# A change to a kernel

A Trainium2 kernel in raw Bass. Each change is traced through the code before it is run; then its result is given, and at the end why.

## The inputs

From the reference program:

~~~python
D_MODEL = 1024
BATCH = 1
SEQ = 256
DEPTH = 1
MEM_LEN = 256
MLA_NOPE = 128
MLA_ROPE = 64
MLA_V = 128
MLA_HEADS = D_MODEL // MLA_V
MLA_KV_RANK = 256
GLA_HEADS = 4
GLA_DK = D_MODEL // 2 // GLA_HEADS
GLA_DV = D_MODEL // GLA_HEADS
GLA_GATE_RANK = 16
GLA_GATE_NORMALIZER = 16.0
GLA_CHUNK = 64
MEM_HEADS = 4
MEM_DQK = 64
MEM_DV = D_MODEL // MEM_HEADS
N_BRANCHES = 3
D_FF = 4 * D_MODEL
ATTN_BLOCK = 128
ROPE_THETA = 10000.0
EPS = 1e-6
IN_SPLITS = (
    MLA_HEADS * (MLA_NOPE + MLA_ROPE),
    MLA_KV_RANK,
    MLA_ROPE,
    GLA_HEADS * GLA_DK,
    GLA_HEADS * GLA_DK,
    GLA_HEADS * GLA_DV,
    GLA_GATE_RANK,
    GLA_HEADS * GLA_DV,
    MEM_HEADS * MEM_DQK,
    N_BRANCHES * D_MODEL,
)
D_IN = sum(IN_SPLITS)
SSM_WIDTH = D_MODEL
SSM_GROUP = 16
SSM_GROUPS = SSM_WIDTH // SSM_GROUP
SSM_STATE = 64
SSM_CHUNK = 128
DT_MIN = 1e-3
DT_MAX = 1e-1
HEAD_DIM = 64
HEADS_PER_GROUP = D_MODEL // 128
DILATED_GROUPS = ((128, 1), (512, 4), (2048, 16))
def setup_inputs(seed=0):
    out = dict(first_inputs(seed))
    for name, value in second_inputs(seed + 1).items():
        if name != "x":
            out[name + "_2"] = value
    return out
def setup_inputs(seed=0):
    import zlib
    import numpy as np
    out = dict(_drawn_inputs(seed))
    spreads = {}
    factors = {'g_mix': 4.056,
     'b_gate': 8.0,
     'g_ckv': 8.0,
     'g_q_nope': 8.0,
     'g_k_nope': 8.0,
     'g_q_rope': 8.0,
     'g_k_rope': 8.0,
     'b_gla_gate': 8.0,
     'g_gla_out': 8.0,
     'g_mem': 8.0,
     'g_q_mem': 8.0,
     'g_k_mem': 8.0,
     'g_ffn': 3.342,
     'norm_w_2': 8.0,
     'lam_re_2': 64.0,
     'lam_im_2': 64.0,
     'log_dt_2': 64.0,
     'b_re_2': 64.0,
     'b_im_2': 64.0,
     'c_re_2': 64.0,
     'c_im_2': 64.0,
     'q_norm_w_2': 8.0,
     'k_norm_w_2': 8.0}
    for name, (base, spread) in spreads.items():
        noise = np.random.default_rng([zlib.crc32(name.encode()), seed]).standard_normal(out[name].shape)
        drawn = base * np.exp(spread * noise) if base else spread * noise
        out[name] = __import__('jax').numpy.asarray(drawn.astype(out[name].dtype))
    for name, factor in factors.items():
        out[name] = (out[name] * factor).astype(out[name].dtype)
    return out
~~~

## The kernel

This version passes the check below. Parts that the changes do not touch are left out, as marked.

~~~python
from contextlib import ExitStack
import concourse.bass as bass
from concourse import mybir
import numpy as np
F32 = mybir.dt.float32
I32 = mybir.dt.int32
ACT = mybir.ActivationFunctionType
ALU = mybir.AluOpType
AX = mybir.AxisListType
P = 128
SEQ = 256
TT = SEQ // P
DM = 1024
KD = DM // P
EPS = 1e-6
# ... lines 16 to 18 left out
GH, GK, GV, GR = 4, 128, 256, 16
# ... lines 20 to 31 left out
ST = SG // 2
# ... lines 33 to 44 left out
RING = 3
# ... lines 46 to 51 left out
ROOT_BITS = float(0x5f3759df)
COLS = {}
for _name, _n in (("g_mix", 8), ("g_mem", 8), ("g_ffn", 8), ("norm_w_2", 8), ("g_ckv", 2), ("g_q_nope", 1),
                  ("g_k_nope", 1), ("b_gla_gate", 4), ("d_skip_2", 8)):
    COLS[_name] = (sum(n for _, n in COLS.values()), _n)
NCOLS = sum(n for _, n in COLS.values())
GAINS = (("g_q_rope", 64), ("g_k_rope", 64), ("g_q_mem", 64), ("g_k_mem", 64), ("g_gla_out", 256),
# ... lines 59 to 67 left out
RG, MV, UP = 3, 4, 5
RS = UP + 4
RA, GLU, SO, WP = RS + 1, RS + 2, RS + 3, RS + 4
NG = WP + 1
def jobs_table():
    def halves(g, c0, w="w_in"):
        return [(f"g{g}{'xy'[i]}", f"g{g}{'ab'[i]}", w, 512 * i, 512, c0, DM) for i in range(2)]
    out = [("ckv", "ckv", "w_in", 0, DM, C_CKV, RANK + ROPE)] + halves(0, C_GQ)
    out += [("ga", "ga", "w_in", 0, DM, C_GA, GR)] + halves(1, C_Q)
# ... lines 77 to 96 left out
    return out + halves(SO, 0, "w_ssm_out_2") + halves(WP, 0, "w_o_2")
JOBS = jobs_table()
JOB = {job[0]: n for n, job in enumerate(JOBS)}
OUTS = list(dict.fromkeys(job[1] for job in JOBS if job[1] != "down"))
GROUPS = [f"g{i}" for i in range(NG)]
ORDERS = {i: (1, 5, 2, 7, 3, 6, 4) for i in range(NG)}
ORDERS[UP] = ORDERS[WP] = (1, 2, 5, 7, 3, 6, 4)
# ... lines 104 to 109 left out
for _job in JOBS:
    _pair = next((x for x in BY_TOKENS if _job[0] in x), None)
# ... lines 112 to 117 left out
    elif _job[0] == _pair[0]:
        HALVES += [(_n, _t) for _t in range(2) for _n in _pair]
# ... lines 120 to 122 left out
STREAMED = [n for n, job in enumerate(JOBS) if job[2]]
GATES = (0, 1, 4, 5, 2, 3)
SEMAPHORES = {
    "x_in0": "first tile of x", "x_in1": "second tile of x", "mem_in": "the memory", "ident_in": "the identity",
    "rows_in": "parameters that become columns", "consts_in": "gains, positions and the gate's weight", "masks_in": "masks and levels",
    "bgate0": "bias of the even gates", "bgate1": "bias of the odd gates", "ssm_in": "state space parameters",
    "weights0": "weights in slot 0", "weights1": "weights in slot 1", "weights2": "weights in slot 2",
    "stored": "tiles of the result in DRAM",
    "half_done": "TensorE: halves of jobs", "taken_act": "ScalarE: outputs out of PSUM", "taken_dve": "outputs out of PSUM",
    "turned_ready": "TensorE: groups of transposes", "turned_taken": "ScalarE: groups of transposes out of PSUM",
    "score_ready": "TensorE: banks of scores, values or states", "score_taken": "those banks out of PSUM",
    "act_step": "ScalarE's own", "dve_step": "VectorE's own", "pool_step": "GpSimd's own",
    "group_product": "TensorE: products of the groups of seven, in order", "group_act": "ScalarE: Q1 and Q5 copied, first block out",
    "group_rows": "sums of a group's rows", "group_sums": "sums of a group's weights: T1, T3, T2, T4",
    "second_out": "blocks made of sums alone", "group_z": "Q5 less Q7 out of PSUM", "first_out": "Q6 and the second block out of PSUM", "last_out": "the third block out of PSUM",
    "one_ready": "the column of ones", "x_ss": "squares of a tile of x", "mem_ss": "squares of a tile of the memory",
    "x_rows": "normalised tiles of x", "mem_rows": "normalised tiles of the memory", "ckv_rows": "tiles of the latent",
    "kpe_rows": "rotated key, twice", "q_rows": "queries without rotation", "qpe_rows": "rotated queries",
    "k_rows": "keys without rotation", "m_rows": "memory attention's queries, then keys",
    "dqk_rows": "one group's queries or keys of the dilated attention",
    "angle": "reduced rotary angles", "rope_ready": "ScalarE: cosines and sines",
    "mla_scores": "heads", "mla_exp": "heads", "mem_scores": "heads", "mem_exp": "heads", "dil_scores": "heads",
    "dil_exp": "heads", "dil_norm": "heads whose probabilities are divided by their sum",
    "gate_ln": "ScalarE: ln(1 + exp(-|x|)) of the forget gates", "silu_sig": "ScalarE: sigmoids of a tile's output gates",
    "silu_done": "a tile's output gates times their sigmoids", "level_diff": "exponents of a level",
    "level_exp": "ScalarE: decays of a level", "level_ready": "decayed queries and keys of a level",
    "amat": "lanes of the products within a tile",
    "gate_in": "a tile of one of the last two gates, biased", "gate_sig": "ScalarE: sigmoids of a gate, or of its tile",
    "y_rows": "a tile's half of the gated sum", "residual": "a tile's half of x with a branch's output added",
    "ff_ready": "ScalarE: blocks of squared rows of the feed-forward", "rows_mixed": "a group's sums of squared rows",
    "weights_mixed": "a group's sums of weights, in two parts", "product": "TensorE: products of the last groups",
    "bexp_ready": "GpSimd: B spread over its group's channels", "dt_ready": "ScalarE: exp(log dt)",
    "theta": "angle and log of the modulus", "trig": "ScalarE: cosine, sine and modulus", "lane_rows": "lane parameters",
    "ab_ready": "halves of the step times B", "mixer_out": "gated linear attention's output, normalised", "c_zero": "GpSimd: C zeroed",
    "c_ready": "quarters of C times f", "ca_ready": "halves of that times the step",
    "m0_ready": "TensorE: B times C, by group", "m0_taken": "that product out of PSUM",
    "u_ready": "state space inputs, even and odd steps stacked", "u2_ready": "halves of those stacks",
    "h_ready": "halves of two tiles of states", "ssm_ready": "TensorE: tiles of state space outputs",
    "ssm_taken": "those tiles out of PSUM", "z_silu": "gates times their sigmoids",
    "gelu_z": "argument of the gelu's sigmoid", "gelu_sig": "ScalarE: that sigmoid", "gelu_ready": "halves of the gelu",
    "gates_ready": "ScalarE: sigmoids of both gates, attention's first", "glu_sig": "ScalarE: sigmoids of the glu's blocks",
    "yss": "blocks of the gated state space output",
    "m_sum": "a tile's half of the gated sum", "result": "a tile's half of the result",
}
def done(name, half):
    return HALVES.index((name, half)) + 1
def taken(name):
    own = {"wo0": ("residual", 3), "wo1": ("residual", 4),
           "gate2": ("gate_in", 3), "gate3": ("gate_in", 4)}
    for i, g in enumerate(GROUPS):
        own[g + "a"], own[g + "b"] = ("first_out", i + 1), ("last_out", i + 1)
    if name in own:
        return own[name]
    by_dve = name in BY_DVE
    return ("taken_dve" if by_dve else "taken_act",
            sum(o not in own and (o in BY_DVE) == by_dve for o in OUTS[:OUTS.index(name) + 1]))
def act_at(i, n):
    return 3 * i + n - max(i - SO, 0)
def product_at(i, q):
    return 7 * i + ORDERS[i].index(q) + 1
def squared_blocks(g):
    return 4 * (g // 2) + (3 if g % 2 else 4)
def build(nc, d, out):
    with ExitStack() as ctx:
        def sb(name, shape, dt=F32):
            return ctx.enter_context(nc.sbuf_tensor(name, shape, dt))
        sems = {name: ctx.enter_context(nc.semaphore(name)) for name in SEMAPHORES}
        def sem(name):
            return sems[name]
        ident = sb("ident", [P, P])
# ... lines 193 to 195 left out
        inv = sb("inv", [P, 40])
        ring = sb("ring", [P, RING, KD * 512])
        hT = sb("hT", [P, KD, SEQ])
        xres = sb("xres", [P, TT, DM])
        st = sb("stats", [P, 400])
        gains = sb("gains", [P, sum(w for _, w in GAINS)])
        rope = sb("rope", [P, 2, TT, 40])
        posi = sb("posi", [P, 2 * TT], I32)
# ... lines 204 to 207 left out
        gain, at = {}, 0
        for name, w in GAINS:
            gain[name] = gains[:, at:at + w]
# ... lines 211 to 235 left out
        ckv = a1(640)
# ... lines 237 to 244 left out
        r_gla = a1(2048); xn1 = r_gla
# ... lines 246 to 248 left out
        wgate = a1(512)
# ... lines 250 to 272 left out
        wmix = [[mixed(1024) for _ in range(3)] for _ in range(2)]
        rmix = [[mixed(256) for _ in range(4)] for _ in range(2)]
        assert mixed.at <= a2.at
        mixed_rows = arena[:, mixed.at - 2048:mixed.at]
        powers = [[a2(ST) for _ in range(2)] for _ in range(7)]
# ... lines 278 to 302 left out
        tail_t2 = {RS: m_tok, RA: sig_glu, GLU: m_tok, SO: arena[:, work_at:work_at + 2048], WP: arena[:, work_at + 4096:work_at + 6144]}
        rows_raw = arena[:, work_at + 6144:work_at + 8192]
        tail_rows = {RS: zs, RA: zs, GLU: rows_raw, SO: arena[:, work_at + 2048:work_at + 4096], WP: rows_raw}
        lam = {}
        for i, name in enumerate(("cos", "sin", "mag", "fre", "fim", "ere", "eim", "sq", "sq2", "are", "aim", "mag2")):
            lam[name] = lane[:, 32 * i:32 * i + 32]
        pair = [ctx.enter_context(nc.psum_tensor(f"pair{i}", [P, 1024], F32)) for i in range(2)]
        bank = {k: [ctx.enter_context(nc.psum_tensor(f"{k}{i}", [P, 512], F32)) for i in range(2)]
                for k in ("turned", "score")}
        m0_bank = bank["score"][0]
        first, second = (pair[OUTS.index(f"g{UP + 3}{x}") % 2] for x in "ab")
        product = {1: bank["turned"][0][:, :], 2: first[:, 0:512], 3: first[:, 512:1024], 4: bank["score"][1][:, :], 5: second[:, 0:512],
                   6: second[:, 512:1024], 7: bank["score"][0][:, :]}
        def quarters(g):
            r = hup[:, 1024 * g:1024 * g + 1024].rearrange("p (k t) -> p k t", t=SEQ)
            slot = STREAMED.index(JOB[f"down{g}"]) % RING
# ... lines 319 to 324 left out
        def group(i):
            a, b = (pair[OUTS.index(f"g{i}{x}") % 2] for x in "ab")
            h = {1: a[:, 0:512], 3: a[:, 512:1024], 2: b[:, 0:512], 4: b[:, 512:1024]}
            w = [ring[:, STREAMED.index(JOB[f"g{i}{x}"]) % RING, :].rearrange("p (k n) -> p k n", n=DM) for x in "xy"]
            b11, b12, b21, b22 = (x[:, :, 512 * n:512 * n + 512] for x in w for n in range(2))
            if i < RS:
                t2, t3 = (x.rearrange("p (k n) -> p k n", n=512) for x in ((sum_t2[i], sum_t3) if i < UP else (up_t2, up_t3)))
                if i in (RG, MV):
                    t3 = b12
                rows = sum_rows[i] if i < UP else up_rows
            else:
                t2, t3 = tail_t2[i].rearrange("p (k n) -> p k n", n=512), b12
                rows = tail_rows[i]
            s1, s3, s2, s4 = (rows[:, 512 * n:512 * n + 512].rearrange("p (k t) -> p k t", t=P) for n in range(4))
            x = {MV: memT, GLU: uT, SO: yssT}[i].rearrange("p (k t) -> p k t", t=SEQ) if i in (MV, GLU, SO) else hT
            a11, a12, a21, a22 = (x[:, k:k + 4, P * t:P * t + P] for t in range(2) for k in (0, 4))
            return h, (a11, a12, a21, a22), (b11, b12, b21, b22), (s1, s2, s3, s4), (t2, t3)
# ... lines 342 to 349 left out
            return [x3[:, t, 512 * n:512 * n + 512] for t in range(TT) for n in range(2)]
        def by_channels(x):
            x3 = x.rearrange("p (c t) -> p c t", t=SEQ)
            return [x3[:, 4 * n:4 * n + 4, P * t:P * t + P] for t in range(TT) for n in range(2)]
        def quarter_of_hidden(i, n):
            t, g = n // 2, 2 * (i - UP) + n % 2
            return hup[:, 1024 * g:1024 * g + 1024].rearrange("p (k t) -> p k t", t=SEQ)[:, :, P * t:P * t + P]
        block = ctx.enter_context(nc.Block())
        @block.sync
        def _(sp):
            def rows_of(names):
# ... lines 361 to 372 stand in the diff
                if n >= RING:
                    before = JOBS[STREAMED[n - RING]][0]
                    if before[:-1] in GROUPS:
                        sp.wait_ge(sem("group_product"), product_at(GROUPS.index(before[:-1]), 7 if before[-1] == "x" else 4))
                    else:
                        sp.wait_ge(sem("half_done"), done(before, 1))
# ... lines 379 to 389 stand in the diff
            def link(ins):
# ... lines 391 to 406 stand in the diff
                if n >= 2:
                    pool.wait_ge(sem("taken_dve"), taken(f"gate{GATES[n - 2]}")[1])
                pool.dma_start(bgate[:, 512 * (n % 2):512 * (n % 2) + 512],
                               d["b_gate"][:, 512 * i:512 * i + 512].to_broadcast([P, 512])).then_inc(sem(f"bgate{n % 2}"), 16)
            pool.wait_ge(sem("score_taken"), SCORES)
            bx = bexp.rearrange("p (i j s c) -> p i j s c", i=2, j=ST, s=2)
            for i, name in enumerate(("b_re_2", "b_im_2")):
                pool.dma_start(bnat[:, 512 * i:512 * i + 512].rearrange("p (j c) -> p j c", c=SP_),
                               d[name][0].rearrange("(j a) n c -> (a n) j c", a=2)).then_inc(sem("ssm_in"), 16)
            for i, name in enumerate(("c_re_2", "c_im_2")):
                for half in range(2):
                    pool.dma_start(cnat[:, 1024 * i:1024 * i + 1024].rearrange("p (j h n) -> p j h n", h=2, n=SN)[:, :, half, :],
# ... lines 419 to 432 left out
        def _(act):
            n_turn, count, squared = [0], [0], {}
            def link(ins):
                count[0] += 1
                ins.then_inc(sem("act_step"), 1)
                act.wait_ge(sem("act_step"), count[0])
            def arrived(name, half=1):
                act.wait_ge(sem("half_done"), done(LAST_JOB[name], half))
# ... lines 441 to 446 left out
            def turned(dst, n, scale=None, rows=P):
# ... lines 448 to 450 left out
                src = bank["turned"][i % 2][0:rows, 0:n]
                if scale is None:
                    act.activation(dst, src, ACT.Copy).then_inc(sem("turned_taken"), 1)
                else:
                    w = n // len(scale)
                    for k, s in enumerate(scale):
                        ins = act.activation(dst[:, w * k:w * k + w], src[:, w * k:w * k + w], ACT.Copy, scale=s)
                    ins.then_inc(sem("turned_taken"), 1)
            act.dma_start(ident[:, :], d["c_ident"]).then_inc(sem("ident_in"), 16)
# ... lines 460 to 462 left out
            def row_norm(t, src, lo, name, sink):
                act.activation(sink, src, ACT.Square, accum_out=st[:, 280 + lo // 2 + t:281 + lo // 2 + t]).then_inc(sem(name + "_ss"), 1)
                squared[name] = squared.get(name, 0) + 1
                act.wait_ge(sem(name + "_ss"), squared[name])
            def turned_rows(t, dst, gain_name=None, blocks=(0, 1)):
                for g in blocks:
# ... lines 469 to 471 left out
                    src = bank["turned"][i % 2][:, :].rearrange("p (k n) -> p k n", n=P)
                    if gain_name is None:
                        ins = act.activation(dst[:, 4 * g:4 * g + 4, P * t:P * t + P], src, ACT.Copy)
                    else:
                        for k in range(4):
                            ins = act.activation(dst[:, 4 * g + k, P * t:P * t + P], src[:, k, :], ACT.Copy,
# ... lines 478 to 480 left out
            def group_copy(i, q):
                act.wait_ge(sem("group_product"), product_at(i, q))
# ... lines 483 to 486 left out
                act.activation(temporaries(i)[q == 5], group(i)[0][1 if q == 1 else 3], ACT.Copy).then_inc(sem("group_act"), 1)
            def group_first(i, dst, scale=1.0):
                act.wait_ge(sem("group_product"), product_at(i, 2))
                src = group(i)[0][1]
                if len(dst.shape) == 3:
                    src = src.rearrange("p (c t) -> p c t", t=P)
                act.activation(dst, src, ACT.Relu if UP <= i < RS else ACT.Copy, scale=scale).then_inc(sem("group_act"), 1)
# ... lines 494 to 529 left out
            act.activation(aT[0:GR, :], p[0:GR, 0:SEQ], ACT.Copy).then_inc(sem("taken_act"), 1)
# ... lines 531 to 563 left out
            def exps(tag, n, parts):
                act.wait_ge(sem(tag + "_scores"), n + 1)
                for k, (a, w, t) in enumerate(parts):
                    s = (soft if tag != "dil" else dsoft)
                    half = (512 if tag != "dil" else 1152) * (n % 2)
# ... lines 569 to 599 left out
            def gate_sigmoid(n, half=None):
                g = gate_buf[:, 1024 * (n % 2):1024 * (n % 2) + 1024]
                if half is not None:
                    act.wait_ge(sem("gate_in"), 2 * half + n - 3)
# ... lines 604 to 742 left out
        def _(dve):
            count, n_score, own = [0], [0], {}
            def link(ins):
                count[0] += 1
                ins.then_inc(sem("dve_step"), 1)
                dve.wait_ge(sem("dve_step"), count[0])
            def step(ins):
                count[0] += 1
                ins.then_inc(sem("dve_step"), 1)
            def mark(ins, name):
                own[name] = own.get(name, 0) + 1
                ins.then_inc(sem(name), 1)
                dve.wait_ge(sem(name), own[name])
            def arrived(name, half=1):
                dve.wait_ge(sem("half_done"), done(LAST_JOB[name], half))
                return pair[OUTS.index(name) % 2]
            def scored():
# ... lines 760 to 762 left out
                return bank["score"][i % 2]
            def tt(o, a, b, op):
                return dve.tensor_tensor(o, a, b, op)
            def bc(x, shape):
                return x.to_broadcast(shape)
            def inverse_root(lo, n):
                v, y, a = st[:, lo:lo + n], st[:, lo + n:lo + 2 * n], st[:, 300:300 + n]
                link(dve.tensor_scalar(y.bitcast(I32), v.bitcast(I32), -0.5, ROOT_BITS, ALU.mult, ALU.add))
                for _step in range(3):
# ... lines 772 to 774 left out
            def mean(dst, src, n):
                link(dve.tensor_scalar(dst, src, 1.0 / n, EPS, ALU.mult, ALU.add))
            def row_norm(t, src, dst, lo, name):
                own[name + "_s"] = own.get(name + "_s", 0) + 1
                dve.wait_ge(sem(name + "_ss"), own[name + "_s"])
                a = lo + 2 * t
                mean(st[:, a:a + 1], st[:, 280 + lo // 2 + t:281 + lo // 2 + t], DM)
                inverse_root(a, 1)
                mark(dve.tensor_scalar(dst, src, st[:, a + 1:a + 2], None, ALU.mult), name + "_rows")
# ... lines 784 to 792 left out
            def group_rows(i):
                _, (a11, a12, a21, a22), _, (s1, s2, s3, s4), _ = group(i)
                mark(tt(s1, a21, a22, ALU.subtract), "group_rows")
                mark(tt(s3, a11, a21, ALU.subtract), "group_rows")
                link(tt(s2, s3, a22, ALU.add))
                mark(tt(s4, a12, s2, ALU.subtract), "group_rows")
            def weights_in(name):
                n = STREAMED.index(JOB[name])
                dve.wait_ge(sem(f"weights{n % RING}"), 16 * (n // RING + 1))
            def group_t1(i):
                _, _, (b11, b12, _, _), _, (t2, _) = group(i)
                weights_in(f"g{i}x")
                if i and i != RA:
                    dve.wait_ge(sem("group_product"), product_at(i - 1 if i != GLU else RS, 6))
                mark(tt(t2, b11, b12, ALU.add), "group_sums")
            def group_t3(i):
                _, _, (_, b12, _, b22), _, (_, t3) = group(i)
                weights_in(f"g{i}y")
                if 0 < i < RS:
                    dve.wait_ge(sem("group_product"), product_at(i - 1, 7))
                mark(tt(t3, b12, b22, ALU.add), "group_sums")
            def group_t2(i):
                _, _, (_, _, _, b22), _, (t2, _) = group(i)
                dve.wait_ge(sem("group_product"), product_at(i, 5))
                mark(tt(t2, t2, b22, ALU.add), "group_sums")
            def group_z(i):
                _, q5, z, _ = temporaries(i)
                dve.wait_ge(sem("group_product"), product_at(i, 7))
                dve.wait_ge(sem("group_act"), act_at(i, 2))
                mark(tt(z, q5, group(i)[0][4], ALU.subtract), "group_z")
            def group_t4(i):
                _, _, (_, _, b21, b22), _, (t2, _) = group(i)
                weights_in(f"g{i}y")
                dve.wait_ge(sem("group_product"), product_at(i, 2))
                mark(tt(b21, t2, b21, ALU.add), "group_sums")
            def blocks(x, dst):
                return x.rearrange("p (c t) -> p c t", t=P) if len(dst.shape) == 3 else x
            def group_v(i):
                q1, _, _, v = temporaries(i)
                dve.wait_ge(sem("group_product"), product_at(i, 6))
                dve.wait_ge(sem("group_act"), act_at(i, 2))
                link(tt(v, group(i)[0][2], q1, ALU.subtract))
            def group_c12(i, c12):
                dve.wait_ge(sem("group_product"), product_at(i, 3))
                dve.wait_ge(sem("group_act"), act_at(i, 3))
                mark(tt(c12, blocks(group(i)[0][3], c12), blocks(temporaries(i)[3], c12), ALU.add), "first_out")
            def group_c22(i, c22):
                _, _, z, v = temporaries(i)
                mark(tt(c22, blocks(z, c22), blocks(v, c22), ALU.add), "second_out")
            def group_middle(i, c12, c22):
                group_v(i)
                group_c12(i, c12)
                group_c22(i, c22)
            def group_last(i, c21):
# ... lines 847 to 854 stand in the diff
            for t in range(TT):
                row_norm(t, mem_tok[:, DM * t:DM * t + DM], mem_tok[:, DM * t:DM * t + DM], 4, "mem")
            group_t3(0)
            group_t2(0)
            dve.wait_ge(sem("consts_in"), 16 * (6 + len(GAINS)))
            link(dve.tensor_copy(posf[:, :], posi[:, :]))
            ang, turns = rope[:, 1, :, :], rope[:, 0, :, :]
            for t in range(TT):
                link(dve.tensor_scalar(ang[:, t, 0:32], inv[:, 0:32], posf[:, t:t + 1], None, ALU.mult))
                link(dve.tensor_scalar(ang[:, t, 32:40], inv[:, 32:40], posf[:, TT + t:TT + t + 1], None, ALU.mult))
            mark(reduce_angle(ang, turns, P), "angle")
            group_z(0)
# ... lines 867 to 873 left out
            dve.wait_ge(sem("taken_act"), taken("ckv")[1])
            ck = ckv.rearrange("p (t c) -> p t c", c=RANK + ROPE)
# ... lines 876 to 886 left out
            link(tt(kr, kr, bc(gain["g_k_rope"].unsqueeze(1), [P, TT, ROPE]), ALU.mult))
# ... lines 888 to 892 left out
            step(tt(tmp[0], x1, cos_a, ALU.mult))
            step(tt(tmp[1], x2, sin_a, ALU.mult))
            step(tt(tmp[2], x1, sin_a, ALU.mult))
# ... lines 896 to 902 left out
            group_z(1)
# ... lines 904 to 935 left out
            link(tt(q16[:, :, NOPE:QW], q16[:, :, NOPE:QW], bc(gain["g_q_rope"].unsqueeze(1), [P, 16, ROPE]), ALU.mult))
# ... lines 937 to 942 left out
            step(tt(tmp[0], x1, cosb, ALU.mult))
            step(tt(tmp[1], x2, sinb, ALU.mult))
            step(tt(tmp[2], x1, sinb, ALU.mult))
# ... lines 946 to 1080 left out
            for i in range(9):
# ... lines 1082 to 1098 left out
                elif i == 2:
                    src = p[:, 0:256].rearrange("p (b n) -> p b n", n=32)
                    link(dve.tensor_copy(am3[0:32, :, 32:64], src[0:32]))
                    taken_score(dve.tensor_copy(am3[64:96, :, 96:128], src[64:96]))
                else:
                    k = i - 3 if i else 5
                    mask = bc(lv3[:, k:k + 1, :], [P, 8, 32])
                    src = p[:, 0:256].rearrange("p (b n) -> p b n", n=32)
# ... lines 1107 to 1242 left out
            def mix(g):
# ... lines 1244 to 1252 left out
                dve.wait_ge(sem(f"weights{n % RING}"), 16 * (n // RING + 1))
# ... lines 1254 to 1290 left out
            every, low, high = slice(0, ST), slice(0, ST // 2), slice(ST // 2, ST)
# ... lines 1292 to 1450 left out
            for s in range(DH // 2 + 1):
                if s == 2:
                    group_c12(RA, ra4[1])
                if s < DH // 2:
                    for src, at, w, mask, a in ((0, 384, 512, masks[:, 1:3, :].rearrange("p g s -> p (g s)"), 132),
# ... lines 1456 to 1468 left out
                    for h in (2 * s, 2 * s + 1):
# ... lines 1470 to 1472 left out
                        step(dve.tensor_scalar(buf[:, 0:384], buf[:, 0:384], st[:, c + 10:c + 11], None, ALU.mult))
# ... lines 1474 to 1480 left out
                if s == 1:
                    group_z(RA)
# ... lines 1483 to 1488 left out
                if s == 3:
                    group_t2(GLU)
                    group_z(GLU)
# ... lines 1492 to 1495 left out
            for n, k in enumerate((0, 1, 3, 2)):
# ... lines 1497 to 1503 left out
            x4 = [xres[:, t, 512 * i:512 * i + 512] for t in range(TT) for i in range(2)]
# ... lines 1505 to 1512 left out
            def gated(dst, src, r, name=None):
                ins = tt(dst, src, r, ALU.mult)
                mark(ins, name) if name else link(ins)
            h, (_, _, z, v) = group(SO)[0], temporaries(SO)
            group_t3(SO)
            dve.wait_ge(sem("gates_ready"), 2)
            dve.wait_ge(sem("group_product"), product_at(SO, 2))
            w = asig[:, 0:512]
            gated(w, h[1], rs4[0])
            mark(tt(m4[0], m4[0], w, ALU.add), "m_sum")
            group_t2(SO)
            group_t4(SO)
            group_z(SO)
            dve.wait_ge(sem("group_product"), product_at(SO, 3))
            gated(w, h[3], rs4[1], "first_out")
            link(tt(m4[1], m4[1], w, ALU.add))
            gated(w, z, rs4[3], "second_out")
            link(tt(m4[3], m4[3], w, ALU.add))
            group_v(SO)
            for k, name in ((1, "m_sum"), (3, "m_sum"), (2, None)):
                gated(w, v, rs4[k])
                ins = tt(m4[k], m4[k], w, ALU.add if name else ALU.subtract)
                mark(ins, name) if name else link(ins)
            dve.wait_ge(sem("group_product"), product_at(SO, 4))
            gated(w, h[4], rs4[2], "last_out")
            mark(tt(m4[2], m4[2], w, ALU.add), "m_sum")
            group_t1(WP)
            h, (_, _, z, v) = group(WP)[0], temporaries(WP)
            dve.wait_ge(sem("turned_taken"), T_M)
            group_rows(WP)
            group_t3(WP)
            dve.wait_ge(sem("group_product"), product_at(WP, 2))
            mark(tt(x4[0], h[1], x4[0], ALU.add), "result")
            group_t2(WP)
            group_t4(WP)
            group_z(WP)
            link(tt(x4[3], x4[3], z, ALU.add))
            dve.wait_ge(sem("group_product"), product_at(WP, 3))
            link(tt(x4[1], h[3], x4[1], ALU.add))
            group_v(WP)
# ... lines 1553 to 1560 stand in the diff
            turned_at = {}
            def unit(kind):
                n = n_unit[kind]
                n_unit[kind] += 1
                if n >= 2:
                    pe.wait_ge(sem(kind + "_taken"), n - 1)
                return bank[kind][n % 2]
            def turn(name, blocks):
                b = unit("turned")
                a = 0
                for x in blocks:
                    rows = x.shape[0]
                    ins = pe.transpose(b[0:x.shape[1], a:a + rows], x, ident[0:rows, 0:rows])
# ... lines 1574 to 1576 left out
            def is_turned(name):
                pe.wait_ge(sem("turned_taken"), turned_at[name])
            def matmuls(name, half):
                j = JOB[name]
                _, o, w, r0, rows, c0, cols = JOBS[j]
                p = pair[OUTS.index(o) % 2]
                if w is None:
                    return [(p[:, SEQ * h:SEQ * h + SEQ], wgate[0:GR, P * h:P * h + P], aT[0:GR, :], True, True)
                            for h in (2 * half, 2 * half + 1)]
                nk = rows // P
                ws = ring[:, STREAMED.index(j) % RING, 0:nk * cols].rearrange("p (k n) -> p k n", n=cols)
# ... lines 1588 to 1595 left out
                if o in SPLIT_TOKENS:
                    return [(p[:, SEQ * c + P * half:SEQ * c + P * half + P], ws[:, k, P * c:P * c + P],
                             act_(k)[:, P * half:P * half + P], k == 0, k == nk - 1) for c in range(4) for k in range(nk)]
                if cols < P:
                    return [(p[0:cols, 0:SEQ], ws[:, k, :], act_(k), k == 0, k == nk - 1)
                            for k in range(nk // 2 * half, nk // 2 * (half + 1))]
                if o in CHANNEL_MAJOR:
                    return [(p[:, SEQ * c:SEQ * c + SEQ], ws[:, k, P * c:P * c + P], act_(k), k == 0, k == nk - 1)
                            for c in (2 * half, 2 * half + 1) for k in range(nk)]
                return [(p[:, 512 * half:512 * half + cols], act_(k)[:, P * half:P * half + P], ws[:, k, :], k == 0, k == nk - 1) for k in range(nk)]
            finished = [0]
            def half_job(name, half, sub=0, of=1):
                j = JOB[name]
                o = JOBS[j][1]
                if half == 0 and sub == 0:
                    if JOBS[j][2]:
                        n = STREAMED.index(j)
                        pe.wait_ge(sem(f"weights{n % RING}"), 16 * (n // RING + 1))
                    i = OUTS.index(o)
                    if i >= 2 and FIRST_JOB[o] == name:
                        by, v = taken(OUTS[i - 2])
                        pe.wait_ge(sem(by), v)
                mm = matmuls(name, half)
                n = len(mm)
                lo, hi = n * sub // of, n * (sub + 1) // of
                for o_, s, m, a, b in mm[lo:hi]:
                    ins = pe.matmul(o_, s, m, start=a, stop=b)
                if sub == of - 1:
                    assert HALVES[finished[0]] == (name, half), (HALVES[finished[0]], name, half)
                    finished[0] += 1
                    ins.then_inc(sem("half_done"), 1)
            def part(name, q):
                half_job(name, q // 2, q % 2, 2)
            def job(name):
                half_job(name, 0)
                half_job(name, 1)
# ... lines 1632 to 1635 left out
            def turn_rows(name, x, t, blocks=(0, 1)):
                for g in blocks:
                    turn(name, [x[:, DM * t + P * k:DM * t + P * k + P] for k in range(4 * g, 4 * g + 4)])
# ... lines 1639 to 1641 left out
            def group_multiply(i, q, channels=False, sub=0, of=1):
                h, (a11, a12, a21, a22), (b11, b12, b21, b22), (s1, s2, s3, s4), (t2, t3) = group(i)
                a, b = OUTS.index(f"g{i}a"), OUTS.index(f"g{i}b")
                def came(name):
                    n = STREAMED.index(JOB[name])
                    pe.wait_ge(sem(f"weights{n % RING}"), 16 * (n // RING + 1))
                def summed(n):
                    pe.wait_ge(sem("group_sums"), 4 * i + n)
# ... lines 1650 to 1654 left out
                bank_, rows, weights = {1: (1, a11, b11), 5: (3, s1, t2), 2: (1, a12, b21), 7: (4, s3, t3), 3: (3, s4, b22),
                                        6: (2, s2, t2), 4: (4, a22, b21)}[q]
# ... lines 1657 to 1678 left out
                else:
                    summed(4)
                    pe.wait_ge(sem("group_z"), i + 1)
                onto = q in (2, 3, 4)
                if channels:
                    for c in range(4 * sub // of, 4 * (sub + 1) // of):
                        for k in range(4):
                            ins = pe.matmul(h[bank_][:, P * c:P * c + P], weights[:, k, P * c:P * c + P], rows[:, k, :],
                                            start=not onto and c == 0 and k == 0, stop=k == 3, skip_group_check=True)
                else:
                    for k in range(4 * sub // of, 4 * (sub + 1) // of):
                        ins = pe.matmul(h[bank_], rows[:, k, :], weights[:, k, :], start=not onto and k == 0, stop=k == 3,
                                        skip_group_check=True)
# ... lines 1692 to 1705 stand in the diff
            group_multiply(0, 5, True)
            pe.wait_ge(sem("mem_rows"), 1)
            turn_rows("mem", mem_tok, 0)
            group_multiply(0, 2, True)
            pe.wait_ge(sem("mem_rows"), 2)
            turn_rows("mem", mem_tok, 1)
            for q in (7, 3, 6, 4):
                group_multiply(0, q, True)
            job("ga")
            group_multiply(1, 1)
            group_multiply(1, 5)
            pe.wait_ge(sem("ckv_rows"), 2)
            ck = ckv.rearrange("p (t c) -> p t c", c=RANK + ROPE)
            turn("ckv", [ck[:, t, P * k:P * k + P] for k in range(2) for t in range(TT)])
# ... lines 1720 to 1724 left out
            pe.wait_ge(sem("consts_in"), 16 * (6 + len(GAINS)))
            job("gg")
            job("q2")
            is_turned("ckv")
# ... lines 1729 to 1753 left out
            is_turned("kn")
            for h in range(MH + 2):
# ... lines 1756 to 1765 left out
                if h < MH:
                    b = unit("score")
                    r = slice(64 * (h % 2), 64 * (h % 2) + 64)
# ... lines 1769 to 1778 left out
                if h >= 2:
                    i = h - 2
                    is_turned(f"mla{i}")
                    b = unit("score")
# ... lines 1783 to 1793 left out
            is_turned("km")
            vm3 = vm.rearrange("p (t c) -> p t c", c=DM)
            vg3 = vg.rearrange("p (t c) -> p t c", c=DM)
            for i in range(9):
# ... lines 1798 to 1801 left out
                if i < EH:
                    b = unit("score")
# ... lines 1804 to 1874 left out
            pe.wait_ge(sem("x_rows"), 3)
# ... lines 1876 to 1882 left out
            pe.wait_ge(sem("x_rows"), 4)
# ... lines 1884 to 1925 left out
            for g in range(6):
                n = STREAMED.index(JOB[f"down{g}"])
                pe.wait_ge(sem("ff_ready"), squared_blocks(g))
                pe.wait_ge(sem(f"weights{n % RING}"), 16 * (n // RING + 1))
# ... lines 1930 to 1947 left out
            pe.wait_ge(sem(f"weights{n % RING}"), 16 * (n // RING + 1))
# ... lines 1949 to 1957 left out
            pe.wait_ge(sem(f"weights{n % RING}"), 16 * (n // RING + 1))
# ... lines 1959 to 1965 left out
            pe.wait_ge(sem("x_rows"), 5)
# ... lines 1967 to 1970 left out
            pe.wait_ge(sem("x_rows"), 6)
# ... lines 1972 to 2030 left out
            for n, name in enumerate(("dq2", "dk0", "dk1", "dk2")):
# ... lines 2032 to 2040 left out
            is_turned("dqk5")
# ... lines 2042 to 2051 left out
            def pair_scores(products):
                two = [unit("score") for _ in range(2)]
                for n, (cols, g, t, w) in enumerate(products):
                    for e, b in enumerate(two):
                        r = slice(64 * e, 64 * e + 64)
# ... lines 2057 to 2060 left out
            def dil_values(pair_):
                b = unit("score")
# ... lines 2063 to 2070 left out
            for s in range(DH // 2 + 1):
                if s < DH // 2:
                    pair_scores([(slice(256 * g, 256 * g + 256), g, 1, 256) for g in range(2)])
                    eighth()
                    pair_scores([(slice(0, 256), 2, 1, 256)])
                    eighth()
                    pair_scores([(slice(P * g, P * g + P), g, 0, P) for g in range(NDIL)])
                eighth()
                if s:
                    is_turned(f"dil{2 * s - 1}")
# ... lines 2081 to 2091 left out
            pe.wait_ge(sem("score_taken"), n_unit["score"])
# ... lines 2093 to 2097 left out
            pe.wait_ge(sem("m_sum"), 1)
            turn_rows("m", m_tok, 0, (0,))
            for q in (6, 4):
                group_multiply(SO, q)
            pe.wait_ge(sem("m_sum"), 2)
            turn_rows("m first", m_tok, 0, (1,))
            is_turned("m")
            group_multiply(WP, 1)
            for n, g in enumerate((1, 0)):
                pe.wait_ge(sem("m_sum"), 3 + n)
                turn_rows("m", m_tok, 1, (g,))
            assert n_unit["turned"] == T_M, n_unit
# ... lines 2110 to 2117 stand in the diff
        "c_re_2", "c_im_2", "d_skip_2", "w_glu_2", "q_norm_w_2", "k_norm_w_2", "w_ssm_out_2", "w_attn_out_2", "w_o_2"]
def constants():
    p, k = np.arange(P)[:, None], np.arange(SEQ)[None, :]
    back = P + p - k
    masks = [np.where(back >= 0, 0.0, NEG)]
    for window, dil in ((128, 1), (512, 4), (2048, 16)):
        masks.append(np.where((back >= 0) & (back <= window) & (back % dil == 0), 0.0, NEG))
    j, i = np.arange(P)[:, None] % 32, np.arange(32)[None, :]
    levels = [((j // (2 * s) == i // (2 * s)) & (j % (2 * s) < s) & (i % (2 * s) >= s)) for s in LEVELS if s < 32]
    levels.append(i == j)
    one = np.float32(1)
    inv1 = one / (np.float32(10000.0) ** (np.arange(0, ROPE, 2, dtype=np.float32) / np.float32(ROPE)))
    inv2 = np.float32(500000.0) ** (-np.arange(0, RD, 2, dtype=np.float32) / np.float32(RD))
    inv = np.concatenate([inv1, inv2]).astype(np.float32)
    return {
# ... lines 2133 to 2135 left out
        "c_inv": np.ascontiguousarray(np.broadcast_to(inv, (P, inv.size))),
    }
def kernel(**inputs):
# ... lines 2139 to 2148 left out
    for name, a in arrays.items():
        aps[name[3:]] = nc.dram_tensor(name, a.shape, _mybir.dt.from_np(a.dtype), kind="ExternalInput").ap()
# ... lines 2151 to 2154 left out
~~~

## The check

Each version is built for the chip and then run in the instruction-level simulator with its race detector on. The run must end, and the outputs must be finite and agree with the reference within bounds. A version can fail by a data race, a semaphore race, a deadlock, NaN or inf, wrong values, a read of memory that it has not written, or a refusal by the build. The simulator fills memory that was never written with NaN and refuses most reads of bytes that still belong to an earlier tile.

## Change 1, to the kernel above

~~~diff
--- before.py
+++ after.py
@@ -361,12 +361,26 @@
                 for name in names:
                     a, n = COLS[name]
                     sp.dma_start(prow[a:a + n, :], d[name].rearrange("o (a b) -> (o a) b", b=P)).then_inc(sem("rows_in"), 16)
+            def constants_of_rows():
+                sp.dma_start(inv[:, :], d["c_inv"]).then_inc(sem("consts_in"), 16)
+                for i, name in enumerate(("positions", "positions_2")):
+                    for t in range(TT):
+                        sp.dma_start(posi[:, TT * i + t:TT * i + t + 1],
+                                     d[name][:, P * t:P * t + P].rearrange("o (p a) -> (o p) a", a=1)).then_inc(sem("consts_in"), 16)
+                sp.dma_start(wgate[0:GR, :], d["w_gla_gate"][0]).then_inc(sem("consts_in"), 16)
+                for name, w in GAINS:
+                    src = d[name].rearrange("o a b -> o (a b)") if len(d[name].shape) == 3 else d[name]
+                    sp.dma_start(gain[name], src.to_broadcast([P, w])).then_inc(sem("consts_in"), 16)
             sp.dma_start(xres[:, 0, :], d["x"][0, 0:P, :]).then_inc(sem("x_in0"), 16)
             sp.dma_start(xres[:, 1, :], d["x"][0, P:2 * P, :]).then_inc(sem("x_in1"), 16)
             rows_of(list(COLS)[4:])
             for n, j in enumerate(STREAMED):
                 name, _, w, r0, rows, c0, cols = JOBS[j]
                 slot = n % RING
+                if n == 1:
+                    sp.wait_ge(sem("x_in1"), 16)
+                if n == RING:
+                    constants_of_rows()
                 if n == 2:
                     sp.dma_start(mem_tok.rearrange("p (t c) -> p t c", c=DM),
                                  d["mem"][0].rearrange("(t p) c -> p t c", p=P)).then_inc(sem("mem_in"), 16)
@@ -379,11 +393,10 @@
                 dst = ring[:, slot, 0:rows // P * cols].rearrange("p (k n) -> p k n", n=cols)
                 src = d[w][0, r0:r0 + rows, c0:c0 + cols].rearrange("(k p) n -> p k n", p=P)
                 sp.dma_start(dst, src).then_inc(sem(f"weights{slot}"), 16)
-            for n, (t, i) in enumerate(((0, 0), (0, 1), (1, 1), (1, 0))):
+            for n, (t, c, w) in enumerate(((0, 0, 512), (0, 512, 512), (1, 512, 512), (1, 0, 256), (1, 256, 256))):
                 sp.wait_ge(sem("result"), n + 1)
-                sp.dma_start(out[0, P * t:P * t + P, 512 * i:512 * i + 512],
-                             xres[:, t, 512 * i:512 * i + 512]).then_inc(sem("stored"), 16)
-            sp.wait_ge(sem("stored"), 64)
+                sp.dma_start(out[0, P * t:P * t + P, c:c + w], xres[:, t, c:c + w]).then_inc(sem("stored"), 16)
+            sp.wait_ge(sem("stored"), 80)
         @block.gpsimd
         def _(pool):
             count = [0]
@@ -391,16 +404,7 @@
                 count[0] += 1
                 ins.then_inc(sem("pool_step"), 1)
                 pool.wait_ge(sem("pool_step"), count[0])
-            pool.wait_ge(sem("weights0"), 16)
-            pool.dma_start(inv[:, :], d["c_inv"]).then_inc(sem("consts_in"), 16)
-            for i, name in enumerate(("positions", "positions_2")):
-                for t in range(TT):
-                    pool.dma_start(posi[:, TT * i + t:TT * i + t + 1],
-                                   d[name][:, P * t:P * t + P].rearrange("o (p a) -> (o p) a", a=1)).then_inc(sem("consts_in"), 16)
-            pool.dma_start(wgate[0:GR, :], d["w_gla_gate"][0]).then_inc(sem("consts_in"), 16)
-            for name, w in GAINS:
-                src = d[name].rearrange("o a b -> o (a b)") if len(d[name].shape) == 3 else d[name]
-                pool.dma_start(gain[name], src.to_broadcast([P, w])).then_inc(sem("consts_in"), 16)
+            pool.wait_ge(sem("weights2"), 16)
             pool.dma_start(masks[:, :, :], d["c_masks"]).then_inc(sem("masks_in"), 16)
             pool.dma_start(levels.rearrange("p (l n) -> p l n", n=32), d["c_levels"]).then_inc(sem("masks_in"), 16)
             for n, i in enumerate(GATES):
@@ -847,8 +851,27 @@
                 dve.wait_ge(sem("group_product"), product_at(i, 4))
                 mark(tt(c21, blocks(group(i)[0][4], c21), blocks(temporaries(i)[3], c21), ALU.subtract), "last_out")
             mark(dve.memset(st[:, 399:400], 1.0), "one_ready")
-            for t in range(TT):
-                row_norm(t, xres[:, t, :], xn1[:, DM * t:DM * t + DM], 0, "x")
+            def root_steps(a, scratch):
+                v, y, w = st[:, a:a + 1], st[:, a + 1:a + 2], st[:, scratch:scratch + 1]
+                yield dve.tensor_scalar(v, st[:, 280 + a // 2:281 + a // 2], 1.0 / DM, EPS, ALU.mult, ALU.add)
+                yield dve.tensor_scalar(y.bitcast(I32), v.bitcast(I32), -0.5, ROOT_BITS, ALU.mult, ALU.add)
+                for _step in range(3):
+                    yield tt(w, y, y, ALU.mult)
+                    yield dve.scalar_tensor_tensor(w, w, -0.5, v, ALU.mult, ALU.mult)
+                    yield dve.scalar_tensor_tensor(y, w, 1.5, y, ALU.add, ALU.mult)
+            roots = [root_steps(0, 300), root_steps(2, 302)]
+            dve.wait_ge(sem("x_ss"), 1)
+            for _step in range(6):
+                link(next(roots[0]))
+            dve.wait_ge(sem("x_ss"), 2)
+            for _step in range(5):
+                step(next(roots[0]))
+                link(next(roots[1]))
+            own["x_s"] = 2
+            mark(dve.tensor_scalar(xn1[:, 0:DM], xres[:, 0, :], st[:, 1:2], None, ALU.mult), "x_rows")
+            for _step in range(6):
+                link(next(roots[1]))
+            mark(dve.tensor_scalar(xn1[:, DM:2 * DM], xres[:, 1, :], st[:, 3:4], None, ALU.mult), "x_rows")
             dve.wait_ge(sem("turned_taken"), 5)
             group_rows(0)
             group_t1(0)
@@ -1553,8 +1576,9 @@
             link(tt(x4[2], x4[2], v, ALU.subtract))
             mark(tt(x4[1], x4[1], v, ALU.add), "result")
             mark(tt(x4[3], x4[3], v, ALU.add), "result")
-            dve.wait_ge(sem("group_product"), product_at(WP, 4))
-            mark(tt(x4[2], h[4], x4[2], ALU.add), "result")
+            for n in range(2):
+                dve.wait_ge(sem("group_product"), product_at(WP, 4) + n)
+                mark(tt(x4[2][:, 256 * n:256 * n + 256], h[4][:, 256 * n:256 * n + 256], x4[2][:, 256 * n:256 * n + 256], ALU.add), "result")
         @block.tensor
         def _(pe):
             n_unit = {"turned": 0, "score": 0}
@@ -1692,14 +1716,21 @@
                 if sub == of - 1:
                     ins.then_inc(sem("group_product"), 1)
             pe.wait_ge(sem("ident_in"), 16)
+            for _n in range(10):
+                pe.matmul(bank["score"][0][:, 0:P], ident[:, :], ident[:, :], start=True, stop=True)
             pe.wait_ge(sem("rows_in"), 16 * len(COLS))
             turn("cols", [prow[:, :]])
+            for _n in range(3):
+                pe.matmul(bank["score"][0][:, 0:P], ident[:, :], ident[:, :], start=True, stop=True)
             pe.wait_ge(sem("x_rows"), 1)
-            turn_rows("x first", xn1, 0)
+            turn_rows("x low", xn1, 0, (0,))
+            turn_rows("x first", xn1, 0, (1,))
+            is_turned("x low")
+            half_job("ckv", 0, 0, 2)
             pe.wait_ge(sem("x_rows"), 2)
             turn_rows("x", xn1, 1)
             is_turned("x first")
-            half_job("ckv", 0)
+            half_job("ckv", 0, 1, 2)
             is_turned("x")
             half_job("ckv", 1)
             group_multiply(0, 1, True)
@@ -2110,8 +2141,16 @@
             is_turned("m first")
             group_multiply(WP, 2)
             is_turned("m")
-            for q in (5, 7, 3, 6, 4):
+            for q in (5, 7, 3, 6):
                 group_multiply(WP, q)
+            h, (_, _, _, a22), (_, _, b21, _), _, _ = group(WP)
+            pe.wait_ge(sem("group_sums"), 4 * WP + 4)
+            pe.wait_ge(sem("group_z"), WP + 1)
+            for n in range(2):
+                for k in range(4):
+                    ins = pe.matmul(h[4][:, 256 * n:256 * n + 256], a22[:, k, :], b21[:, k, 256 * n:256 * n + 256],
+                                    start=False, stop=k == 3, skip_group_check=True)
+                ins.then_inc(sem("group_product"), 1)
 _INS = ["x", "mem", "positions", "g_mix", "w_in", "b_gate", "g_ckv", "w_ukv", "g_q_nope", "g_k_nope", "g_q_rope",
         "g_k_rope", "w_gla_gate", "b_gla_gate", "g_gla_out", "g_mem", "w_mem_kv", "g_q_mem", "g_k_mem", "w_o", "g_ffn",
         "w_up", "w_down", "positions_2", "norm_w_2", "w_in_2", "lam_re_2", "lam_im_2", "log_dt_2", "b_re_2", "b_im_2",
~~~

### Trace

1. The diff, in order.
   - SP gains `constants_of_rows()` (`inv`, `posi`, `wgate`, `gain`, on `consts_in`), called at `n == RING`, and a wait on `x_in1` at `n == 1`.
   - SP stores five pieces of `xres`, and the last wait is 80.
   - GpSimd loses those constant DMAs, and its first wait becomes `weights2` >= 16.
   - VectorE replaces two `row_norm` calls by interleaved `root_steps`, with scratch columns 300 and 302 of `st`.
   - VectorE's last update of `x4[2]` becomes two halves of 256 columns.
   - TensorE gains 10 and 3 matmuls of `ident` into `bank["score"][0]`, splits the transposes of tile 0 ("x low", "x first") and splits `ckv` half 0.
   - TensorE's last product, `WP` q = 4, is unrolled into two column halves with two increments of `group_product`.

2. Do the moved constants still add up? One for `inv`, four for `posi`, one for `wgate` and one per gain make 6 + `len(GAINS)` DMAs of 16. VectorE and TensorE wait for `16 * (6 + len(GAINS))`, the full total, so partial completions cannot satisfy it. The removed GpSimd wait on `weights0` ordered only the start of these loads. `[P, w]` broadcasts and one-element rows are plain copies without a cast, which the hardware queues allow.

3. Can SP now stall? At n = 0 it issues `ckv` weights. At n = 1 it waits for `x_in1`, whose DMA it issued earlier and which depends on no engine. At n = 2 it issues the memory and slot 2. At n = 3 the constants precede the slot wait, so they do not depend on TensorE freeing slot 0. GpSimd's `weights2` >= 16 is met by the n = 2 load. The next increment of that semaphore, for n = 5, is issued only after TensorE used slot 2, behind the first load. No cycle appears.

4. The roots. Each generator yields 1 + 1 + 9 = 11 instructions. `roots[0]` runs 6, then 5; `roots[1]` runs 5, then 6.
   - In the shared loop, `step` increments `dve_step` and the following `link` waits for the total count, which covers both instructions. Within a trip the two touch columns 0, 1, 300 and columns 2, 3, 302: disjoint.
   - After the fifth trip `st[:, 1:2]` is final, and the wait has passed before `xn1[:, 0:DM]` is formed from it.
   - Sources are 280 + 0 and 280 + 1, the columns ScalarE filled before `x_ss` 1 and 2. `280 + a // 2` gives the same columns as the old formula.
   - `own["x_s"] = 2` makes the next `row_norm` of "x" wait for 3. `mark` keeps `x_rows` at 1 and 2.
   - The printed Newton steps are y², times -0.5 times v, plus 1.5, times y: an inverse root. Column 302 is written before it is read.

5. Do the added `ident` matmuls disturb the score bank? They follow `ident_in`, read a `[128,128]` operand and write columns 0 to 127 of one bank. Nothing reads the result. TensorE's writes land in issue order, as the Trainium skill's PSUM page states, so the first later group there begins after them, and `start=True` clears their bits.

6. The transposes of x. Units are "cols" 0, "x low" 1, "x first" 2, and two for "x": five in total, as the wait `turned_taken` >= 5 in VectorE expects. The block order (tile 0 blocks 0 and 1, then tile 1) is what ScalarE's default `blocks=(0, 1)` takes.
   - `half_job("ckv", 0, 0, 2)` takes 8·0//2 to 8·1//2, so k = 0 to 3. With 320 columns, the last `return` of `matmuls` applies if none of the omitted branches does; it reads channel blocks 0 to 3 of tile 0, those "x low" fills.
   - The second call takes k = 4 to 7 after "x first". The transposes between them go to the `turned` banks, so the open sum in `pair` keeps its bits. `half_done` still rises once for the half.

7. The five stores. The marks of "result" come as `x4[0]`, `x4[1]`, `x4[3]`, then `x4[2]` twice. `x4` runs over t, then i, so these are (0, 0), (0, 512), (1, 512), (1, 0) and (1, 256): the SP list exactly. Five times 16 is 80.

8. The unrolled last product. `group_multiply` has `4: (4, a22, b21)` and `onto` true for q = 4. The new code uses `a22`, `b21`, `h[4]`, `start=False`, and repeats `group_sums` >= 4·WP + 4 and `group_z` >= WP + 1. `ORDERS[WP]` ends in 4, so `product_at(WP, 4)` is 7·WP + 7. Halves 0 and 1 raise the semaphore to 7·WP + 7 and 7·WP + 8, the values VectorE waits for. Values and counts are right.

9. Which bank do the halves share? `pair` is `[P, 1024]` fp32, two banks of 512. In `group`, `4: b[:, 512:1024]` is exactly one 2 KiB bank.
   - TensorE's trip n = 0 writes columns 0 to 255 with four matmuls and increments.
   - Without any wait, trip n = 1 writes columns 256 to 511 of the same bank, all 128 partitions.
   - VectorE, released at 7·WP + 7, issues `tt(x4[2][:, 0:256], h[4][:, 0:256], ...)`, reading that bank on all four quadrants.
   - Its wait for 7·WP + 8 comes only before the second half, and TensorE waits for nothing from VectorE between the halves.

10. Do disjoint columns excuse it? The bytes do not overlap, but the Trainium skill's PSUM page says that a TensorE write and a VectorE read of one bank and quadrant at once raise `PSUM_COLLISION`, even at disjoint columns, and that ordering must be by bank. VectorE may be late with its additions of `v` after q = 6, but nothing enforces that. In the old form VectorE waited until the whole bank was written.

11. Other readers: `group_z(WP)` reads `h[4]` before q = 4, and `group_z` >= WP + 1 closes that. `h[3]` is read in another bank.

12. The start of the kernel, the constants, the counts and the stores close. One fault remains, at the very end: VectorE's read of the first half of `h[4]` is unordered against TensorE's write of the second half in the same PSUM bank. The forecast is a PSUM bank conflict reported as a race; the values themselves would be right if bank granularity were not checked.

Verdict before the run: it fails with a data race (chance of passing: 24 in 100).

### Result

The version failed with a data race.

~~~text
PsumBankConflict: PSUM bank conflict (core 0): DVE READ(pair1) and the earlier PE WRITE(pair1) both use PSUM bank 3, partitions 0-31, and nothing orders them: the earlier instruction is PE instruction #2689 and engine DVE is only synchronized with PE instructions through #2685.
Prior Instruction I-6953 :  PE Matmult out=[dt.float32@pair1_set+768:[[1024, 128], [1, 256]]] in=[dt.float32@ring_set+11520:[[12288, 128], [1, 256]], dt.float32@hT_set+1920:[[2048, 128], [1, 128]]] start_tensor_calc=False stop_tensor_calc=True tile_size=(128, 128) tile_position=(0, 0)  update:S[group_product]++1
Current Instruction I-3641 : DVE TensorTensor wait:S[group_product]>=98 out=[dt.float32@xres_set+1024:[[2048, 128], [1, 256]]] in=[dt.float32@pair1_set+512:[[1024, 128], [1, 256]], dt.float32@xres_set+1024:[[2048, 128], [1, 256]]] op=AluOpType.add  update:S[result]++1
~~~

## Trying a fix

Steps 9 and 10 found this fault. DVE's wait for 98 is `product_at(WP, 4) + n` at n = 0 and covers PE only through #2685; matmul #2689, writing `pair1` from column 768 with increment 99, is unordered. Waiting for 99 before either read suffices.

~~~diff
--- before.py
+++ after.py
@@ -1578,5 +1578,5 @@
             mark(tt(x4[3], x4[3], v, ALU.add), "result")
             for n in range(2):
-                dve.wait_ge(sem("group_product"), product_at(WP, 4) + n)
+                dve.wait_ge(sem("group_product"), product_at(WP, 4) + 1)
                 mark(tt(x4[2][:, 256 * n:256 * n + 256], h[4][:, 256 * n:256 * n + 256], x4[2][:, 256 * n:256 * n + 256], ALU.add), "result")
         @block.tensor
~~~

Both additions now follow TensorE's last matmul of the kernel, so no write remains to meet a read in bank 3. The two additions, five marks of `result` and five stores stay, with the final wait at 80. TensorE reaches exactly 99 and waits for nothing new, so no deadlock arises. The remaining risk is a second fault elsewhere in the change that this report hid, such as one at the start. Chance of passing: 92 in 100.

The patched version passed the check.

The run confirms that with the first wait raised to 99 no conflict is reported, and that counts and values hold in the simulator; the patched version was not run on a chip. The patch cures the fault: VectorE reads the bank only after both halves are written. It gives up the overlap of the first addition with the right half's product. In the printed lines no wait for 98 remains, so there the first increment releases nothing by itself; the split additions and the five stores stay.

## Why change 1 failed

The deciding rule comes from the Trainium skill's PSUM page and the message: engines must be ordered by bank and quadrant, not by address. In the passing kernel a single increment followed the whole product, so the bank was finished before VectorE read it. A chip could be harmed too: the page reports that disjoint columns of one bank still collide, with an error and wrong read data, if the accesses overlap in time.

The trace in hindsight. Step 9 decided it, and step 10 supplied the bank rule. Step 2 has one false phrase: the removed wait "ordered only the start of these loads". It stood first in GpSimd's program and so also preceded the DMAs of `masks` and `levels`; `weights2` >= 16 takes its place, so nothing follows from it. Step 12's remark that the values would be right cannot be taken for a chip, where a colliding read can return wrong data. The counts hold: 11 root instructions, five groups of transposes, five stores making 80, and 98 and 99 on `group_product`. Step 6's order of ScalarE's copies and step 8's match with the old waits rest partly on left-out lines. The patched version keeps the constants, roots, `ident` matmuls, split transposes, split stores and the waits on `group_sums` and `group_z`, and it passed, which settles those doubts for the simulator.

To carry over. When a product's increment is split so that a reader can start on the first part, check that the part still being written lies in another PSUM bank (or quadrant) than the part being read, or that a wait orders the read and the write; disjoint columns are not enough.
